# Final layer norm: two of the eight token tiles moved from the Vector engine to the Scalar and GpSimd engines

A Trainium2 kernel in raw Bass, reviewed for correctness before it was run.

## The reference

~~~python
import jax, jax.numpy as jnp
from jax import lax
import numpy as np
D_MODEL = 1024
BATCH = 1
SEQ = 1024
DEPTH = 1
CHUNK = 64
N_META = 16
A_HEADS = 4
A_DK = 128
A_DV = 128
A_WIDTH = A_HEADS * A_DK
B_Q_HEADS = 8
B_KV_HEADS = 2
B_HEAD_DIM = 64
B_GROUP = B_Q_HEADS // B_KV_HEADS
B_WIDTH = B_Q_HEADS * B_HEAD_DIM
B_KV_WIDTH = B_KV_HEADS * B_HEAD_DIM
WINDOW = 128
WINDOW_CHUNKS = WINDOW // CHUNK
ROPE_THETA = 500000.0
ROPE_DIM = B_HEAD_DIM // 4
D_FF = 4 * D_MODEL
LN_EPS = 1e-5
RMS_EPS = 1e-6
ALPHA = (2 * DEPTH) ** 0.25
BETA = (8 * DEPTH) ** -0.25
NEG = -1e30
IN_SEGMENTS = (
    (A_WIDTH, 1.0),
    (A_WIDTH, 1.0),
    (A_HEADS * A_DV, BETA),
    (A_HEADS * A_DV, 1.0),
    (B_WIDTH, 1.0),
    (B_KV_WIDTH, 1.0),
    (B_KV_WIDTH, BETA),
    (D_MODEL, 1.0),
    (D_MODEL, 1.0),
)
IN_COLS = sum(s for s, _ in IN_SEGMENTS)
kernel_name = "hybrid_hgrn2_swa_sink_block"
def layer_norm(x, g, b):
    xf = x.astype(jnp.float32)
    mu = jnp.mean(xf, -1, keepdims=True)
    var = jnp.mean(jnp.square(xf - mu), -1, keepdims=True)
    y = (xf - mu) * lax.rsqrt(var + LN_EPS) * g.astype(jnp.float32) + b.astype(jnp.float32)
    return y.astype(x.dtype)
def partial_rope(x, pos):
    half = ROPE_DIM // 2
    inv = jnp.power(jnp.float32(ROPE_THETA), -jnp.arange(half, dtype=jnp.float32) / half)
    ang = pos.astype(jnp.float32)[:, None] * inv[None, :]
    cos = jnp.cos(ang)[None, :, None, :]
    sin = jnp.sin(ang)[None, :, None, :]
    xr = x[..., :ROPE_DIM].astype(jnp.float32)
    x1, x2 = xr[..., :half], xr[..., half:]
    rot = jnp.concatenate([x1 * cos - x2 * sin, x2 * cos + x1 * sin], -1).astype(x.dtype)
    return jnp.concatenate([rot, x[..., ROPE_DIM:]], -1)
def sink_softmax(s, sink):
    sk = jnp.broadcast_to(sink.astype(jnp.float32)[:, :, None, None], s.shape[:-1] + (1,))
    p = jax.nn.softmax(jnp.concatenate([s, sk], -1), axis=-1)
    return p[..., :-1]
def swa_sink_attention(q, k, v, sink):
    bsz, L = q.shape[0], q.shape[1]
    n_chunks = (L - N_META) // CHUNK
    scale = B_HEAD_DIM ** -0.5
    qg = q.reshape(bsz, L, B_KV_HEADS, B_GROUP, B_HEAD_DIM)
    q_m = qg[:, :N_META]
    q_r = qg[:, N_META:].reshape(bsz, n_chunks, CHUNK, B_KV_HEADS, B_GROUP, B_HEAD_DIM)
    k_m, v_m = k[:, :N_META], v[:, :N_META]
    k_r = k[:, N_META:].reshape(bsz, n_chunks, CHUNK, B_KV_HEADS, B_HEAD_DIM)
    v_r = v[:, N_META:].reshape(bsz, n_chunks, CHUNK, B_KV_HEADS, B_HEAD_DIM)
    s_m = jnp.einsum('bqjgd,bkjd->bjgqk', q_m, k_m).astype(jnp.float32) * scale
    p_m = sink_softmax(s_m, sink)
    o_m = jnp.einsum('bjgqk,bkjd->bqjgd', p_m.astype(v.dtype), v_m)
    o_m = o_m.reshape(bsz, N_META, B_WIDTH)
    def shift(a, w):
        return jnp.concatenate([jnp.zeros_like(a[:, :w]), a[:, :-w]], 1)
    meta_k = jnp.broadcast_to(k_m[:, None], (bsz, n_chunks) + k_m.shape[1:])
    meta_v = jnp.broadcast_to(v_m[:, None], (bsz, n_chunks) + v_m.shape[1:])
    shifts = list(range(WINDOW_CHUNKS - 1, 0, -1))
    k_win = jnp.concatenate([meta_k] + [shift(k_r, w) for w in shifts] + [k_r], 2)
    v_win = jnp.concatenate([meta_v] + [shift(v_r, w) for w in shifts] + [v_r], 2)
    j = jnp.arange(n_chunks)
    valid = jnp.concatenate(
        [jnp.ones((n_chunks, N_META), bool)]
        + [jnp.broadcast_to((j >= w)[:, None], (n_chunks, CHUNK)) for w in shifts]
        + [jnp.ones((n_chunks, CHUNK), bool)], 1)
    s = jnp.einsum('bncjgd,bnkjd->bnjgck', q_r, k_win).astype(jnp.float32) * scale
    s = jnp.where(valid[None, :, None, None, None, :], s, NEG)
    p = sink_softmax(s, sink)
    o_r = jnp.einsum('bnjgck,bnkjd->bncjgd', p.astype(v.dtype), v_win)
    o_r = o_r.reshape(bsz, n_chunks * CHUNK, B_WIDTH)
    return jnp.concatenate([o_m, o_r], 1)
def hgrn2_chunk(state, q, k, v, log_f):
    c = q.shape[1]
    b = jnp.cumsum(log_f, axis=1)
    causal = jnp.tril(jnp.ones((c, c), bool))
    diff = b[:, :, None] - b[:, None, :]
    decay = jnp.exp(jnp.where(causal[None, :, :, None, None], diff, -jnp.inf))
    attn = jnp.einsum('bthk,bshk,btshk->bhts', q, k, decay)
    o = jnp.einsum('bhts,bshv->bthv', attn, v)
    o = o + jnp.einsum('bthk,bhkv->bthv', q * jnp.exp(b), state)
    b_last = b[:, -1]
    k_dec = k * jnp.exp(b_last[:, None] - b)
    new_state = jnp.exp(b_last)[..., None] * state + jnp.einsum('bshk,bshv->bhkv', k_dec, v)
    return new_state, o
def hgrn2_mix(q, k, v, log_f):
    bsz, L = q.shape[0], q.shape[1]
    n_chunks = (L - N_META) // CHUNK
    s0 = jnp.zeros((bsz, A_HEADS, A_DK, A_DV), jnp.float32)
    s_meta, o_meta = hgrn2_chunk(s0, q[:, :N_META], k[:, :N_META], v[:, :N_META], log_f[:, :N_META])
    def to_chunks(a):
        a = a[:, N_META:].reshape(bsz, n_chunks, CHUNK, a.shape[2], a.shape[3])
        return jnp.swapaxes(a, 0, 1)
    def step(s, inp):
        return hgrn2_chunk(s, *inp)
    _, o_r = lax.scan(step, s_meta, (to_chunks(q), to_chunks(k), to_chunks(v), to_chunks(log_f)))
    o_r = jnp.swapaxes(o_r, 0, 1).reshape(bsz, n_chunks * CHUNK, A_HEADS, A_DV)
    return jnp.concatenate([o_meta, o_r], 1)
def hgrn2_branch(q_pre, f_pre, i_in, g_pre, lower_bound, norm_g):
    bsz, L = q_pre.shape[0], q_pre.shape[1]
    q = jax.nn.silu(q_pre.astype(jnp.float32)).reshape(bsz, L, A_HEADS, A_DK)
    lb = lower_bound.reshape(A_HEADS, A_DK)
    f = lb + (1.0 - lb) * jax.nn.sigmoid(f_pre.astype(jnp.float32).reshape(bsz, L, A_HEADS, A_DK))
    k = 1.0 - f
    v = i_in.astype(jnp.float32).reshape(bsz, L, A_HEADS, A_DV)
    o = hgrn2_mix(q, k, v, jnp.log(f))
    o = o * lax.rsqrt(jnp.mean(jnp.square(o), -1, keepdims=True) + RMS_EPS)
    o = o.reshape(bsz, L, A_HEADS * A_DV) * norm_g.astype(jnp.float32)
    o = o * jax.nn.silu(g_pre.astype(jnp.float32))
    return o.astype(q_pre.dtype)
def setup_inputs(seed: int = 0) -> dict:
    key = jax.random.key(seed)
    ks = jax.random.split(key, 20)
    def nrm(k, shape, s):
        return jax.random.normal(k, shape, jnp.float32) * s
    col_scale = jnp.concatenate([jnp.full((n,), s, jnp.float32) for n, s in IN_SEGMENTS])
    return {
        "x": nrm(ks[0], (BATCH, SEQ, D_MODEL), 1.0),
        "meta_tokens": nrm(ks[1], (N_META, D_MODEL), 1.0),
        "ln_emb_g": 1.0 + nrm(ks[2], (D_MODEL,), 0.02),
        "ln_emb_b": nrm(ks[3], (D_MODEL,), 0.02),
        "w_in": nrm(ks[4], (DEPTH, D_MODEL, IN_COLS), D_MODEL ** -0.5) * col_scale,
        "b_gate": nrm(ks[5], (DEPTH, 2 * D_MODEL), 0.02),
        "lb_logits": nrm(ks[6], (DEPTH + 1, A_WIDTH), 0.5),
        "a_norm_g": 1.0 + nrm(ks[7], (DEPTH, A_HEADS * A_DV), 0.02),
        "sink": nrm(ks[8], (DEPTH, B_Q_HEADS), 0.5),
        "w_proj_a": nrm(ks[9], (DEPTH, A_HEADS * A_DV, D_MODEL), (A_HEADS * A_DV) ** -0.5),
        "w_proj_b": nrm(ks[10], (DEPTH, B_WIDTH, D_MODEL), B_WIDTH ** -0.5),
        "w_o": nrm(ks[11], (DEPTH, D_MODEL, D_MODEL), D_MODEL ** -0.5 * BETA),
        "ln1_g": 1.0 + nrm(ks[12], (DEPTH, D_MODEL), 0.02),
        "ln1_b": nrm(ks[13], (DEPTH, D_MODEL), 0.02),
        "w_up": nrm(ks[14], (DEPTH, D_MODEL, D_FF), D_MODEL ** -0.5),
        "w_down": nrm(ks[15], (DEPTH, D_FF, D_MODEL), D_FF ** -0.5 * BETA),
        "ln2_g": 1.0 + nrm(ks[16], (DEPTH, D_MODEL), 0.02),
        "ln2_b": nrm(ks[17], (DEPTH, D_MODEL), 0.02),
    }
def reference(x, meta_tokens, ln_emb_g, ln_emb_b, w_in, b_gate, lb_logits, a_norm_g, sink,
              w_proj_a, w_proj_b, w_o, ln1_g, ln1_b, w_up, w_down, ln2_g, ln2_b):
    bsz = x.shape[0]
    meta = jnp.broadcast_to(meta_tokens.astype(x.dtype)[None], (bsz, N_META, D_MODEL))
    h = layer_norm(jnp.concatenate([meta, x], 1), ln_emb_g, ln_emb_b)
    L = h.shape[1]
    pos = jnp.arange(L, dtype=jnp.int32)
    lower_bounds = jnp.cumsum(jax.nn.softmax(lb_logits.astype(jnp.float32), axis=0), axis=0)
    split_idx = [int(v) for v in np.cumsum([n for n, _ in IN_SEGMENTS])[:-1]]
    for l in range(DEPTH):
        proj = h @ w_in[l]
        a_q, a_f, a_i, a_g, b_q, b_k, b_v, g_a, g_b = jnp.split(proj, split_idx, axis=-1)
        out_a = hgrn2_branch(a_q, a_f, a_i, a_g, lower_bounds[l], a_norm_g[l])
        q = partial_rope(b_q.reshape(bsz, L, B_Q_HEADS, B_HEAD_DIM), pos)
        k = partial_rope(b_k.reshape(bsz, L, B_KV_HEADS, B_HEAD_DIM), pos)
        v = b_v.reshape(bsz, L, B_KV_HEADS, B_HEAD_DIM)
        out_b = swa_sink_attention(q, k, v, sink[l].reshape(B_KV_HEADS, B_GROUP))
        gates = jax.nn.sigmoid((jnp.concatenate([g_a, g_b], -1) + b_gate[l]).astype(jnp.float32)).astype(h.dtype)
        merged = gates[..., :D_MODEL] * (out_a @ w_proj_a[l]) + gates[..., D_MODEL:] * (out_b @ w_proj_b[l])
        h = layer_norm(ALPHA * h + merged @ w_o[l], ln1_g[l], ln1_b[l])
        ff = jnp.square(jax.nn.relu(h @ w_up[l])) @ w_down[l]
        h = layer_norm(ALPHA * h + ff, ln2_g[l], ln2_b[l])
    return h[:, N_META:]
_drawn_inputs = setup_inputs
def setup_inputs(seed=0):
    import zlib
    import numpy as np
    out = dict(_drawn_inputs(seed))
    spreads = {}
    factors = {'meta_tokens': 5.953,
     'b_gate': 8.0,
     'lb_logits': 5.724,
     'a_norm_g': 25.968,
     'sink': 200.0,
     'ln1_g': 2.776,
     'ln2_g': 23.454,
     'ln2_b': 23.53,
     'w_proj_b': 11.345,
     'ln1_b': 6.706}
    for name, (base, spread) in spreads.items():
        noise = np.random.default_rng([zlib.crc32(name.encode()), seed]).standard_normal(out[name].shape)
        drawn = base * np.exp(spread * noise) if base else spread * noise
        out[name] = __import__('jax').numpy.asarray(drawn.astype(out[name].dtype))
    for name, factor in factors.items():
        out[name] = (out[name] * factor).astype(out[name].dtype)
    return out
~~~

## The kernel before

This version passed the check below.

Parts that the change does not touch are left out, as marked.

~~~python
import numpy as np
import concourse.bass as bass
from concourse import mybir
P = 128
D = 1024
T = 1024
META = 16
CHUNK = 64
TA = T + META
NT = T // P
KT = D // P
HEADS = 4
QH = 8
FF = 4096
NBLK = 8
FT = FF // NBLK // P
HALF = 512
LN_EPS = 1e-5
RMS_EPS = 1e-6
ALPHA = 2.0 ** 0.25
SCALE = 64 ** -0.5
TINY = 1e-19
NEG = -1e30
LEVELS = [32, 16, 8, 4, 2, 1]
NL = len(LEVELS)
LVW = NL * CHUNK // 2
KD, QE = NL, NL + 1
SLOTS = 8
F_CUTS = [0, 348, 694, TA]
N_FU = 3 * HEADS
C_Q, C_F, C_I, C_G, C_BQ, C_BK, C_GATE = 0, 512, 1024, 1536, 2048, 2560, 2816
F32 = mybir.dt.float32
F32R = mybir.dt.float32r
ALU = mybir.AluOpType
ACT = mybir.ActivationFunctionType
AX = mybir.AxisListType.X
N_C = 22
N_D = N_C + 2 * NT
N_E = N_D + 8
N_F = N_E + 8
SLOT_GA, SLOT_GB = 6, 7
WO_UNITS = [(0, 0), (1, 0), (0, 1), (1, 1)] + [(t, c) for t in range(2, NT) for c in range(2)]
class Tally:
    def __init__(self, sem):
        self.sem, self.n, self.var, self.per = sem, 0, None, 0
    def now(self):
        return self.n if self.var is None else self.n + self.var * self.per
    def begin(self, var, per):
        self.var, self.per, self.start = var, per, self.n
    def end(self, times):
        assert self.n - self.start == self.per, (self.n - self.start, self.per)
        self.n = self.start + self.per * times
        self.var = None
def build(nc, x, meta_tokens, ln_emb_g, ln_emb_b, w_in, b_gate, lb_logits, a_norm_g, sink, w_proj_a,
          w_proj_b, w_o, ln1_g, ln1_b, w_up, w_down, ln2_g, ln2_b, c_ident, c_mask, c_rope, out):
# ... lines 56 to 63 left out
    def internal(name, shape):
        return nc.dram_tensor(name, shape, F32, kind="Internal").ap()
# ... lines 66 to 73 left out
    limit = 229344
    def sb(name, shape, dt=F32, at=None):
        o = base[0] if at is None else at
        nbytes = 4 * int(np.prod(shape[1:]))
        t = nc.alloc_sbuf_tensor_at(name, shape, dt, offset=o)
        if at is None:
            base[0] = (o + nbytes + 31) // 32 * 32
        assert o + nbytes <= limit, (name, o + nbytes)
# ... lines 82 to 85 left out
    mT_hi = sb("mT_hi", [P, KT, T], F32R, at=R1)
    mT_lo = sb("mT_lo", [P, KT, T], F32R, at=R1 + 4 * KT * T)
    u_hi = sb("u_hi", [P, FT, T], F32R, at=R1)
    u_lo = sb("u_lo", [P, FT, T], F32R, at=R1 + 4 * FT * T)
    y = sb("y", [P, NT, D], F32, at=R1 + 8 * FT * T)
    w_hi = sb("w_hi", [P, SLOTS, D], F32R)
    RL = base[0]
    w_lo = sb("w_lo", [P, SLOTS, D], F32R)
    w_raw = sb("w_raw", [P, SLOTS, D], F32, at=RL)
    ident = sb("ident", [P, P])
    lbl = sb("lbl", [P, 2, HEADS])
    lbe = sb("lbe", [P, 2, HEADS])
    lbm = sb("lbm", [P, HEADS])
    lb = sb("lb", [P, HEADS])
    oml = sb("oml", [P, HEADS])
    noml = sb("noml", [P, HEADS])
    normg = sb("normg", [P, HEADS])
    bgate = sb("bgate", [P, 2, KT])
    sinks = sb("sinks", [P, QH])
    negsink = sb("negsink", [P, QH])
    stats = sb("stats", [P, 2, 2, 6])
    mv = sb("mv", [P, 2, 2])
    rstd = sb("rstd", [P, 2, 2])
    neghalf = sb("neghalf", [P, 4])
    yscale = sb("yscale", [P, NBLK])
    R2 = base[0] = (base[0] + 31) // 32 * 32
    xb = sb("xb", [P, 3, D])
    lng = sb("lng", [P, D])
    lnb = sb("lnb", [P, D])
    fst = sb("fst", [P, HEADS, TA])
    st = sb("st", [P, 6, HALF])
    sg = sb("sg", [P, 2, HALF])
    qtm = sb("qtm", [P, 2, HALF])
    A_end = base[0]
    ktm = sb("ktm", [P, 4, 2, 2, 64], at=R2)
    kTs = sb("kTs", [P, 4, 2, P], at=R2 + 4096)
    vst = sb("vst", [P, 4, P], at=R2 + 8192)
    rope = sb("rope", [P, NT + 1, 2, 8], at=R2 + 10240)
    rtmp = sb("rtmp", [P, 4, QH * 8], at=R2 + 10240 + 576)
    scanmask = sb("scanmask", [P, TA], at=R2 + 12288)
    kmeta = sb("kmeta", [P, HEADS, META], at=R2 + 12288 + 4160)
    dmeta = sb("dmeta", [P, HEADS, META], at=R2 + 12288 + 4416)
    vmeta = sb("vmeta", [META, HALF])
    vmb = sb("vmb", [P, HALF])
    zero = sb("zero", [P, P])
    pin = sb("pin", [P, 3, HALF])
    S0 = sb("S0", [P, HEADS, P])
    kwin = sb("kwin", [P, 2, 2, META + P])
    vwin = sb("vwin", [P, 2, P])
    C_keep = base[0]
    base[0] = R2
    X = sb("X", [P, NL + 2, HALF])
# ... lines 138 to 176 left out
    RE = base[0]
# ... lines 178 to 192 left out
    us = sb("us", [P, 2, HALF])
    l2g = sb("l2g", [P, D], at=RE)
    l2b = sb("l2b", [P, D], at=RE + 4096)
    ps_guard = nc.psum_tensor("ps", [P, 8, HALF], F32)
    ps = ps_guard.__enter__()
    names = {}
    def sem(name):
        names[name] = nc.semaphore(name)
        return names[name].__enter__()
    x_in = [sem(f"x_in{i}") for i in range(3)]
    tab_in = sem("tables_in")
    small_in = sem("small_tables_in")
    rope_in = sem("rope_in")
    h_saved = [sem(f"h_saved{i}") for i in range(3)]
    st_saved = [sem(f"stage_saved{i}") for i in range(6)]
    kv_saved = [sem(f"kv_saved{i}") for i in range(4)]
    pad_saved = sem("pads_saved")
    b_saved = sem("b_saved")
    vmb_in = sem("vmeta_blocks_in")
    w_landed = [sem(f"w_landed{i}") for i in range(SLOTS)]
    qkb_in, v_in, g_in, q_in, vw_in = sem("qkb_in"), sem("v_in"), sem("g_in"), sem("qT_in"), sem("vwin_in")
    mask_in = sem("masks_in")
    gate_saved = [sem(f"gate_saved{i}") for i in range(2)]
    oa_saved, ob_saved = sem("oa_saved"), sem("ob_saved")
    mix_in = [sem(f"mix_in{i}") for i in range(4)]
    gt_in = [sem(f"gt_in{i}") for i in range(2)]
    hb_in = [sem(f"hb_in{i}") for i in range(3)]
    h1_saved = [sem(f"h1_saved{i}") for i in range(3)]
    l1_in, y_in, l2_in, out_saved = sem("ln1_in"), sem("y_in"), sem("ln2_in"), sem("out_saved")
    w_split = sem("w_split")
    pool_const, pool_rstd, pool_D, pool_probm, pool_orms = (sem("pool_const"), sem("pool_rstd"), sem("pool_D"),
                                                            sem("pool_probm"), sem("pool_orms"))
    pool_seq = sem("pool_seq")
    pool_passed, act_passed, pe_passed = sem("pool_passed"), sem("act_passed"), sem("pe_passed")
    pe_hT, pe_tm, pe_cm, pe_qT, pe_kT, pe_meta = (sem("pe_hT"), sem("pe_tm"), sem("pe_cm"),
                                                         sem("pe_qT"), sem("pe_kT"), sem("pe_meta"))
    pe_lv, pe_kdT, pe_gate, pe_U, pe_sc, pe_o, pe_PT, pe_PV, pe_oT, pe_obT = (
        sem(n) for n in ("pe_levels", "pe_kdT", "pe_gate", "pe_U", "pe_scores", "pe_o", "pe_probT", "pe_PV", "pe_oT",
                         "pe_obT"))
    pe_mix, pe_wo, pe_h1T, pe_up, pe_down = (sem("pe_mix"), sem("pe_wo"), sem("pe_h1T"), sem("pe_up"), sem("pe_down"))
    act_whi, dve_wlo = sem("act_w_hi"), sem("dve_w_lo")
    act_lb, act_hi, act_tm, act_cm, act_qT, act_kT, act_ln, act_meta = (
        sem(n) for n in ("act_lb", "act_hT_hi", "act_tm", "act_cm", "act_qT", "act_kT", "act_ln",
                         "act_meta"))
    act_kdT, act_gate, act_prob, act_es, act_E, act_E7, act_dec, act_o, act_PT, act_ob = (
        sem(n) for n in ("act_kdT", "act_gate", "act_prob", "act_sinkexp", "act_E", "act_E_qe", "act_decay", "act_o",
                         "act_probT", "act_ob"))
    act_mixhi, act_sig, act_mhi, act_h1hi, act_ur, act_uhi = (sem(n) for n in (
        "act_mix_hi", "act_sig", "act_m_hi", "act_h1T_hi", "act_relu", "act_u_hi"))
    dve_seq = sem("dve_seq")
    dve_const, dve_lb, dve_stats, dve_h, dve_lo, dve_rope, dve_krope, dve_k, dve_f, dve_scan, dve_meta, dve_kdm, \
        dve_silu = (sem(n) for n in ("dve_const", "dve_lb", "dve_stats", "dve_h", "dve_hT_lo", "dve_rope",
                                     "dve_krope", "dve_k", "dve_f", "dve_scan", "dve_metasub", "dve_kdmeta",
                                     "dve_silu"))
    dve_prod, dve_A, dve_S, dve_nb, dve_osum, dve_X, dve_Xq, dve_on, dve_oa, dve_ob, dve_snk = (
        sem(n) for n in ("dve_prod", "dve_A", "dve_S", "dve_negmax", "dve_osum", "dve_X", "dve_X_qe", "dve_on",
                         "dve_oa", "dve_ob", "dve_sink"))
    dve_mixlo, dve_m, dve_mlo, dve_r, dve_h1, dve_h1lo, dve_us, dve_ulo, dve_y, dve_out = (
        sem(n) for n in ("dve_mix_lo", "dve_m", "dve_m_lo", "dve_r", "dve_h1", "dve_h1T_lo", "dve_usq",
                         "dve_u_lo", "dve_y", "dve_out"))
    def seen(eng, s, v):
        if not (isinstance(v, int) and v <= 0):
            eng.wait_ge(s, v)
    def passed(eng, s, v):
        if not isinstance(v, int):
            eng.sem_inc(s, 1)
    def kview(w, cols, k0=0, kn=KT):
# ... lines 260 to 271 left out
    for c in (C_F, C_Q, C_G):
        a_granules += [kview(w_in, cols(c + P * j, P)) for j in range(4)]
    assert len(a_granules) == N_C
    def a_slot_free(n):
        m = n - SLOTS
# ... lines 277 to 285 left out
    def st_all_saved(eng, before):
        for i in range(6):
            eng.wait_ge(st_saved[i], 16 * len(range(i, before, 6)))
    def h1_all_saved(eng):
        for i in range(3):
            eng.wait_ge(h1_saved[i], 16 * len(range(i, NT, 3)))
    @block.sync
    def _(sp):
# ... lines 294 to 456 left out
        def load_block(b, prior):
            for f in range(FT):
                if prior is None:
                    sp.wait_ge(pe_wo, 2 * NT - 1)
                else:
                    sp.wait_ge(pe_up, 8 * prior + FT + f + 1)
                load_weights(w_up[:, bass.ds(HALF * b + P * f, P)].rearrange("(k p) n -> p k n", p=P), f, 8
                             ).then_inc(w_landed[f], 16)
            for c in range(2):
                for g in range(2):
                    s = 4 + 2 * c + g
                    if prior is None:
                        sp.wait_ge(pe_wo, 2 * NT)
                    else:
                        sp.wait_ge(pe_down, 16 * prior + 15 + c)
                    load_weights(w_down[bass.ds(HALF * b + 2 * P * g, 2 * P), HALF * c:HALF * (c + 1)]
                                 .rearrange("(k p) n -> p k n", p=P), s, 2).then_inc(w_landed[s], 16)
        load_block(0, None)
        sp.wait_ge(pe_wo, 2 * NT)
        h1_all_saved(sp)
        sp.dma_start(y[:, :, :], h1_d.rearrange("t p n -> p t n")).then_inc(y_in, 16)
        with sp.Fori(0, NBLK - 1) as i:
            load_block(i + 1, i)
        sp.wait_ge(dve_ulo, 8 * NBLK)
        sp.wait_ge(act_uhi, 8 * NBLK)
        sp.dma_start(l2g[:, :], ln2_g[0].partition_broadcast(P)).then_inc(l2_in, 16)
        sp.dma_start(l2b[:, :], ln2_b[0].partition_broadcast(P)).then_inc(l2_in, 16)
        for t in range(NT):
            sp.wait_ge(dve_out, t + 1)
            sp.dma_start(out[P * t:P * (t + 1), :], y[:, t, :]).then_inc(out_saved, 16)
        sp.wait_ge(out_saved, 16 * NT)
    landed_before_D = [48] * 6 + [16 * (2 + NT)] * 2
    @block.gpsimd
    def _(pool):
        seq = Tally(pool_seq)
        def link(ins):
            ins.then_inc(pool_seq, 1)
            seq.n += 1
            pool.wait_ge(pool_seq, seq.now())
        def split(n, s, uses):
            pool.wait_ge(w_landed[s], uses)
            passed(pool, pool_passed, uses)
            nc.gpsimd.tensor_scalar(w_hi[:, s, :], w_raw[:, s, :], 1.0, 1.0, ALU.mult, ALU.mult).then_inc(w_split, 1)
            pool.wait_ge(w_split, 2 * n + 1)
            nc.gpsimd.tensor_tensor(w_lo[:, s, :], w_raw[:, s, :], w_hi[:, s, :].bitcast(F32), ALU.subtract
                                    ).then_inc(w_split, 1)
        def inv_sqrt(dst, src, eps, rows, scale=1.0):
            link(nc.gpsimd.tensor_scalar(dst, src, scale, eps, ALU.mult, ALU.add))
            return nc.gpsimd.tensor_tensor(dst, dst, neghalf[0:rows, 0:dst.shape[1]], ALU.pow)
        link(nc.gpsimd.memset(neghalf[:, :], -0.5))
        nc.gpsimd.memset(zero[:, :], 0.0).then_inc(pool_const, 1)
        def low_part(n):
            pool.wait_ge(act_whi, n + 1)
            nc.gpsimd.tensor_tensor(w_lo[:, n, :], w_raw[:, n, :], w_hi[:, n, :].bitcast(F32), ALU.subtract
                                    ).then_inc(w_split, 6 if n == 2 else 2)
        for t in range(NT + 1):
            rows = P if t < NT else META
            pool.wait_ge(dve_stats, t + 1)
            if t >= 2:
                pool.wait_ge(dve_h, t - 1)
            inv_sqrt(rstd[0:rows, t % 2, 0:1], mv[0:rows, t % 2, 1:2], LN_EPS, rows).then_inc(pool_rstd, 1)
            if t == 0:
                low_part(2)
            elif t == 1:
                low_part(3)
            elif t < 6:
                split(t + 2, t + 2, 16)
        for n in range(SLOTS, N_C):
            split(n, n % SLOTS, 16 * (n // SLOTS + 1))
        def decays(p, first):
            pool.wait_ge(qkb_in, 16 * (p + 1))
            if first:
                pool.wait_ge(dve_scan, 4)
                pool.wait_ge(pe_kT, NT + 1)
                pool.wait_ge(vmb_in, 16 * QH)
                for i in range(4):
                    pool.wait_ge(kv_saved[i], 64)
            else:
                pool.wait_ge(pe_lv, p)
                pool.wait_ge(pe_kdT, p)
            for n, h in enumerate(LEVELS):
                b = pin[:, 2, :].rearrange("p (q h) -> p q h", h=2 * h)
                d = X[:, n, :].rearrange("p (q h) -> p q h", h=2 * h)
                mid = b[:, :, h - 1:h].to_broadcast([P, HALF // (2 * h), h])
                nc.gpsimd.tensor_tensor(d[:, :, 0:h], mid, b[:, :, 0:h], ALU.subtract).then_inc(pool_D, 1)
                nc.gpsimd.tensor_tensor(d[:, :, h:2 * h], b[:, :, h:2 * h], mid, ALU.subtract).then_inc(pool_D, 1)
            b = pin[:, 2, :].rearrange("p (q h) -> p q h", h=CHUNK)
            nc.gpsimd.tensor_tensor(X[:, KD, :].rearrange("p (q h) -> p q h", h=CHUNK),
                                    b[:, :, CHUNK - 1:CHUNK].to_broadcast([P, 2 * HEADS, CHUNK]), b, ALU.subtract
                                    ).then_inc(pool_D, 1)
        def pair(p, last):
            if not last:
                decays(p + 1, False)
            pool.wait_ge(act_prob, 2 * p + 2)
            seen(pool, pe_PT, 3 * p)
            passed(pool, pool_passed, p)
            nc.gpsimd.tensor_scalar(probm[:, :].rearrange("p (h m) -> p h m", m=META), prob[:, :, 0:META], 1.0, 1.0,
                                    ALU.mult, ALU.mult).then_inc(pool_probm, 1)
            if not last:
                split(N_C + 2 * p + 2, SLOT_GA, 16 * (p + 4))
            pool.wait_ge(pool_const, 1)
            pool.wait_ge(dve_osum, p + 1)
            seen(pool, dve_on, p)
            passed(pool, pool_passed, p)
            inv_sqrt(orms[:, :], osum[:, :], RMS_EPS, P, 1.0 / P).then_inc(pool_orms, 1)
            if not last:
                split(N_C + 2 * p + 3, SLOT_GB, 16 * (p + 4))
        split(N_C, SLOT_GA, 48)
        split(N_C + 1, SLOT_GB, 48)
        decays(0, True)
        pair(0, False)
        seq.begin(None, 0)
        with pool.Fori(0, NT - 2) as i:
            seq.begin(i, 1)
            pair(i + 1, False)
        seq.end(NT - 2)
        pair(NT - 1, True)
        for j in range(8):
            split(N_D + j, j, landed_before_D[j] + 32)
        for j in range(8):
            split(N_E + j, j, landed_before_D[j] + 48)
        def block_split(b, s0=0):
            for s in range(s0, 8):
                split(N_F + 8 * b + s, s, landed_before_D[s] + 64 + 16 * b)
        for t in range(NT):
            if t == NT - 1:
                for s in range(2):
                    split(N_F + s, s, landed_before_D[s] + 64)
            pool.wait_ge(dve_r, t + 1)
            inv_sqrt(rstd[:, t % 2, 0:1], mv[:, t % 2, 1:2], LN_EPS, P).then_inc(pool_rstd, 1)
        block_split(0, 2)
        with pool.Fori(0, NBLK - 1) as i:
            block_split(i + 1)
        for t in range(NT):
            pool.wait_ge(dve_r, NT + t + 1)
            inv_sqrt(rstd[:, t % 2, 0:1], mv[:, t % 2, 1:2], LN_EPS, P).then_inc(pool_rstd, 1)
    @block.tensor
    def _(pe):
        def mm(o, lhsT, rhs, start, stop):
            return nc.tensor.matmul(o, lhsT, rhs, start=start, stop=stop, skip_group_check=True)
        def gemm_w_stationary(o, s, k_of, moving_hi, moving_lo, ks, first=True, last=True):
            ins = None
            for n, k in enumerate(ks):
                a, z = first and n == 0, last and n == len(ks) - 1
                wh, wl = slot(w_hi, s, k_of)[:, k, :], slot(w_lo, s, k_of)[:, k, :]
                mm(o, wh, moving_hi(k), a, False)
                mm(o, wh, moving_lo(k), False, False)
                ins = mm(o, wl, moving_hi(k), False, z)
            return ins
        def gemm_w_moving(o, s0, per, still_hi, still_lo, nk, as_split=False, midway=None):
            ins = None
            for k in range(nk):
                s, kk = s0 + k // per, k % per
                if midway and k == nk - 4:
                    midway()
                if as_split and kk == 0:
                    if s < 2:
                        pe.wait_ge(dve_wlo, s + 1)
                    else:
                        pe.wait_ge(w_split, 2 * (s + 1))
                wh, wl = slot(w_hi, s, per)[:, kk, :], slot(w_lo, s, per)[:, kk, :]
# ... lines 618 to 633 left out
        def h_part(part, t):
            rows = P if t < NT else META
            return lambda k: part[:, k, P * t:P * t + rows]
        def token_unit(u, t, s0, per, n, width, midway=None):
            rows = P if t < NT else META
            if u >= 2:
# ... lines 640 to 647 left out
        for t in range(NT + 1):
            pe.wait_ge(act_hi, t + 1)
            pe.wait_ge(dve_lo, t + 1)
            token_unit(t, t, 0, 2, 4, HALF, midway=(lambda: transpose_h(t + 1)) if t < NT else None)
        def transpose_q(t):
            pe.wait_ge(dve_rope, t + 1)
# ... lines 654 to 673 left out
        for t in range(NT + 1):
            token_unit(17 + t, t, 0, 4, 10, 256)
            if t == 0:
                transpose_q(NT - 1)
            elif t >= 2:
                transpose_k(t - 2)
        def channel_unit(u, n, lo, hi):
# ... lines 681 to 684 left out
        for u in range(N_FU):
            if u < 2:
                pe.wait_ge(act_tm, 25 + u)
            elif u >= 4:
                pe.wait_ge(act_cm, u - 3)
            channel_unit(u, 10 + u // 3, F_CUTS[u % 3], F_CUTS[u % 3 + 1])
# ... lines 691 to 903 left out
    def _(act):
# ... lines 905 to 933 left out
        for t in range(NT + 1):
# ... lines 935 to 946 left out
            if t == 2:
                act.wait_ge(dve_lb, 1)
                fn(lbe[:, :, :], lbl[:, :, :], ACT.Exp).then_inc(act_lb, 1)
        def qT_out(t):
            act.wait_ge(pe_qT, t + 1)
# ... lines 952 to 1007 left out
        for hd in range(HEADS):
            act.wait_ge(dve_f, hd + 1)
            fn(fst[:, hd, :], fst[:, hd, :], ACT.Ln).then_inc(act_ln, 1)
        def silu_sigmoid(v):
            act.wait_ge(pe_cm, N_FU - 8 + v + 1)
            seen(act, dve_silu, v - 9)
            fn(sg[:, v % 2, :], ps[:, v % 4, :], ACT.Sigmoid).then_inc(act_cm, 1)
            if v >= 9:
                w = v - 1
                save_st(16 + w, head_tokens(0 if w < 16 else 4, w // 2 % 4, w % 2), dve_silu, w - 7)
        def exp_decays(p):
            act.wait_ge(pool_D, 13 * (p + 1))
            fn(X[:, 0:NL + 1, :], X[:, 0:NL + 1, :], ACT.Exp).then_inc(act_E, 1)
        def exp_qe(p):
            act.wait_ge(qkb_in, 16 * (p + 1))
            seen(act, pe_o, p)
            fn(X[:, QE, :], pin[:, 2, :], ACT.Exp).then_inc(act_E7, 1)
        def chunk_decay(p):
            seen(act, dve_S, 2 * p)
            b = pin[:, 2, :].rearrange("p (h c n) -> p h c n", h=HEADS, c=2)
            fn(decay[:, :, :], b[:, :, :, CHUNK - 1], ACT.Exp).then_inc(act_dec, 1)
        for v in range(8, 24):
            silu_sigmoid(v)
# ... lines 1031 to 1035 left out
            if v == 12:
                act.wait_ge(dve_meta, 1)
                fn(dmeta[:, :, :], dmeta[:, :, :], ACT.Exp).then_inc(act_meta, 1)
            if v == 16:
                act.wait_ge(pe_meta, 1)
# ... lines 1041 to 1049 left out
        def gate_out(p, u):
# ... lines 1051 to 1054 left out
            passed(act, act_passed, p)
            fn(gst[:, H, :], ps[:, H, :], ACT.Identity, bias=bgate[:, a, bass.ds(p, 1)]).then_inc(act_gate, 1)
        def save_gate(p, u):
            a, H = divmod(u, 2)
# ... lines 1059 to 1064 left out
        def pair(p, first, last):
# ... lines 1066 to 1069 left out
            for g in range(2):
                act.wait_ge(dve_nb, 2 * p + g + 1)
                if not first:
                    act.wait_ge(pool_probm, p)
                    act.wait_ge(dve_ob, p)
                for hh in range(4):
                    h = 4 * g + hh
                    bank, off = 2 + 2 * g + hh % 2, 256 * (hh // 2)
                    ins = fn(prob[:, h, :], ps[:, bank, off:off + META + P], ACT.Exp, bias=negmax[:, h:h + 1],
                             scale=SCALE, accum_out=rowsum[:, h:h + 1])
                ins.then_inc(act_prob, 1)
            save_gate(p, 0)
            act.wait_ge(dve_snk, one)
            fn(sinkexp[:, :], sinkexp[:, :], ACT.Exp).then_inc(act_es, 1)
            if not last:
                exp_decays(p + 1)
            gate_out(p, 1)
            act.wait_ge(pe_o, one)
            copy(o_sb[:, :, :].rearrange("p h n -> p (h n)"), ps[:, 7, :]).then_inc(act_o, 1)
            save_gate(p, 1)
            if not last:
                exp_qe(p + 1)
            gate_out(p, 2)
            if not last:
                chunk_decay(p + 1)
            for g in range(2):
# ... lines 1096 to 1121 left out
        for n in range(16):
            act.wait_ge(gt_in[n % 2], 16 * (n // 2 + 1))
            fn(gt[:, n % 2, :, :], gt[:, n % 2, :, :], ACT.Sigmoid).then_inc(act_sig, 1)
            if n >= 1:
                m_high(n - 1)
# ... lines 1127 to 1133 left out
            b0 = 4 + 2 * (t % 2)
            if t == NT - 1:
                act.wait_ge(h1_saved[2], 32)
            copy(h1T_hi[:, t, :, :],
                 ps[:, b0:b0 + 2, :].rearrange("p b (k n) -> p (b k) n", n=P)).then_inc(act_h1hi, 1)
        def u_high(b, u):
            H, f = divmod(u, FT)
            act.wait_ge(dve_us, 8 * b + u + 1)
            copy(u_hi[:, f, HALF * H:HALF * (H + 1)], us[:, u % 2, :]).then_inc(act_uhi, 1)
        def ff_block(b, first):
            for u in range(2 * FT):
                act.wait_ge(pe_up, 8 * b + u + 1)
                if not (first and u < 2):
                    act.wait_ge(dve_us, 8 * b + u - 1)
                elif u == 0:
                    h1_all_saved(act)
                    act.wait_ge(dve_h1, NT)
                fn(ur[:, u % 2, :], ps[:, u % 4, :], ACT.Relu).then_inc(act_ur, 1)
                if u >= 1:
                    u_high(b, u - 1)
            u_high(b, 2 * FT - 1)
        ff_block(0, True)
        with act.Fori(1, NBLK) as i:
            ff_block(i, False)
    @block.vector
    def _(dve):
        seq = Tally(dve_seq)
        V = nc.vector
        def mark(ins):
            ins.then_inc(dve_seq, 1)
            seq.n += 1
        def settle():
            dve.wait_ge(dve_seq, seq.now())
        def link(ins):
            mark(ins)
            settle()
        def norm(t_, mean, r, g, b):
            link(V.scalar_tensor_tensor(t_, t_, mean, g, ALU.subtract, ALU.mult))
            return V.scalar_tensor_tensor(t_, t_, r, b, ALU.mult, ALU.add)
        def row_stats(t, tile, rows=P):
            mark(V.bn_stats(stats[0:rows, t % 2, 0, :], tile[:, 0:HALF]))
            link(V.bn_stats(stats[0:rows, t % 2, 1, :], tile[:, HALF:D]))
            return V.bn_aggr(mv[0:rows, t % 2, :], stats[0:rows, t % 2, :, :].rearrange("p a b -> p (a b)"))
        def stats_x(t):
            rows = P if t < NT else META
            dve.wait_ge(x_in[t % 3], 16 * (t // 3 + 1))
            row_stats(t, xb[0:rows, t % 3, :], rows).then_inc(dve_stats, 1)
        def norm_x(t):
            rows = P if t < NT else META
            dve.wait_ge(pool_rstd, t + 1)
            tile = xb[0:rows, t % 3, :]
            norm(tile, mv[0:rows, t % 2, 0:1], rstd[0:rows, t % 2, 0:1], lng[0:rows, :], lnb[0:rows, :]
                 ).then_inc(dve_h, 1)
        def hT_low(t):
# ... lines 1188 to 1202 left out
        for t in range(NT + 1):
# ... lines 1204 to 1213 left out
            if t == 2:
# ... lines 1215 to 1217 left out
                V.tensor_tensor(lbl[:, 1, :], lbl[:, 1, :], lbm[:, :], ALU.subtract).then_inc(dve_lb, 1)
                link(V.tensor_scalar(negsink[:, :], sinks[:, :], -1.0, None, ALU.mult))
            if t == 4:
                dve.wait_ge(act_lb, 1)
                link(V.tensor_tensor(lbm[:, :], lbe[:, 0, :], lbe[:, 1, :], ALU.add))
                link(V.reciprocal(lbm[:, :], lbm[:, :]))
                mark(V.tensor_tensor(lb[:, :], lbe[:, 0, :], lbm[:, :], ALU.mult))
                link(V.tensor_tensor(oml[:, :], lbe[:, 1, :], lbm[:, :], ALU.mult))
                mark(V.tensor_scalar(noml[:, :], oml[:, :], -1.0, None, ALU.mult))
        dve.wait_ge(dve_h, NT + 1)
        link(V.memset(scanmask[:, :], 1.0))
        link(V.memset(scanmask[:, 0:T + 1:CHUNK], 0.0))
        def rotate(t, rows, heads, nh):
# ... lines 1231 to 1237 left out
            mark(V.tensor_tensor(x1, tmp[0], tmp[1], ALU.subtract))
            return V.tensor_tensor(x2, tmp[2], tmp[3], ALU.add)
        dve.wait_ge(rope_in, 16)
        for t in range(NT):
# ... lines 1242 to 1251 left out
        for hd in range(HEADS):
            o, no = oml[:, hd:hd + 1], noml[:, hd:hd + 1]
            for H in range(2):
# ... lines 1255 to 1257 left out
                st_free(dve, idx)
                V.tensor_scalar(st[:, idx % 6, :], fst[:, hd, HALF * H:HALF * (H + 1)], no, o, ALU.mult, ALU.add
                                ).then_inc(dve_k, 1)
            mark(V.tensor_scalar(kmeta[:, hd, :], fst[:, hd, T:TA], no, o, ALU.mult, ALU.add))
            dve.wait_ge(dve_k, 2 * hd + 2)
            settle()
            link(V.tensor_scalar(fst[:, hd, :], fst[:, hd, :], o, lb[:, hd:hd + 1], ALU.mult, ALU.add))
            V.tensor_scalar(fst[:, hd, :], fst[:, hd, :], TINY, None, ALU.max).then_inc(dve_f, 1)
        for hd in range(HEADS):
            dve.wait_ge(act_ln, hd + 1)
            V.tensor_tensor_scan(fst[:, hd, :], scanmask[:, :], fst[:, hd, :], 0.0, ALU.mult, ALU.add
                                 ).then_inc(dve_scan, 1)
        dve.wait_ge(dve_scan, HEADS)
# ... lines 1271 to 1310 left out
        def pair(p, first, last):
# ... lines 1312 to 1345 left out
            dve.wait_ge(dve_nb, 2 * p + 2)
            V.tensor_tensor(sinkexp[:, :], sinks[:, :], negmax[:, :], ALU.add).then_inc(dve_snk, 1)
            dve.wait_ge(act_o, one)
            link(V.tensor_tensor(osq[:, :, :], o_sb[:, :, :], o_sb[:, :, :], ALU.mult))
            V.tensor_reduce(osum[:, :], osq[:, :, :], AX, ALU.add).then_inc(dve_osum, 1)
            dve.wait_ge(pe_o, one)
            dve.wait_ge(pe_U, 2 * p + 2)
            dve.wait_ge(dve_S, 2 * p + 1)
            new_state(p, 1, S1, S0, 6)
            if not last:
                with_qk(p + 1)
            dve.wait_ge(pool_orms, one)
# ... lines 1358 to 1361 left out
            dve.wait_ge(act_prob, 2 * p + 2)
            link(V.tensor_tensor(rden[:, :], rowsum[:, :], sinkexp[:, :], ALU.add))
            link(V.reciprocal(rden[:, :], rden[:, :]))
            if last:
# ... lines 1366 to 1378 left out
        with dve.Fori(0, NT - 2) as i:
            seq.begin(i, per_pair)
            pair(i + 1, False, False)
        seq.end(NT - 2)
        pair(NT - 1, False, True)
        for n in range(16):
# ... lines 1385 to 1393 left out
            link(V.tensor_tensor(t2[:, :], ps[:, 2 * (n % 4) + 1, :], gt[:, n % 2, 1, :], ALU.mult))
            V.tensor_tensor(t1[:, :], t1[:, :], t2[:, :], ALU.add).then_inc(dve_m, 1)
            dve.wait_ge(act_mhi, n + 1)
            hs = slice(HALF * H, HALF * (H + 1))
# ... lines 1398 to 1401 left out
        for t in range(NT):
# ... lines 1403 to 1407 left out
            banks = ps[:, 2 * (t % 2):2 * (t % 2) + 2, :].rearrange("p b n -> p (b n)")
            link(V.scalar_tensor_tensor(hb[:, :], hb[:, :], ALPHA, banks, ALU.mult, ALU.add))
            row_stats(t, hb[:, :]).then_inc(dve_r, 1)
            dve.wait_ge(pool_rstd, NT + 1 + t + 1)
            dve.wait_ge(dve_r, t + 1)
            norm(hb[:, :], mv[:, t % 2, 0:1], rstd[:, t % 2, 0:1], l1g[:, :], l1b[:, :]).then_inc(dve_h1, 1)
            dve.wait_ge(act_h1hi, t + 1)
            b0 = 4 + 2 * (t % 2)
# ... lines 1416 to 1425 left out
        def y_out(t):
            dve.wait_ge(pool_rstd, NT + 1 + NT + t + 1)
            dve.wait_ge(dve_r, NT + t + 1)
            norm(y[:, t, :], mv[:, t % 2, 0:1], rstd[:, t % 2, 0:1], l2g[:, :], l2b[:, :]).then_inc(dve_out, 1)
        def ff_block(b, first, last):
            for u in range(2 * FT):
                dve.wait_ge(act_ur, 8 * b + u + 1)
                if not (first and u < 2):
                    dve.wait_ge(act_uhi, 8 * b + u - 1)
                    dve.wait_ge(dve_ulo, 8 * b + u - 1)
                V.scalar_tensor_tensor(us[:, u % 2, :], ps[:, u % 4, :], 0.0, ur[:, u % 2, :], ALU.max, ALU.mult
                                       ).then_inc(dve_us, 1)
                if u >= 1:
                    u_low(b, u - 1)
            u_low(b, 2 * FT - 1)
            if first:
                dve.wait_ge(y_in, 16)
            else:
                dve.wait_ge(dve_y, 16 * b)
            for t in range(NT):
                for c in range(2):
                    n = 2 * t + c
                    dve.wait_ge(pe_down, 16 * b + n + 1)
                    yy = y[:, t, HALF * c:HALF * (c + 1)]
                    V.scalar_tensor_tensor(yy, yy, yscale[:, bass.ds(b, 1)], ps[:, 4 + n % 4, :], ALU.mult, ALU.add
                                           ).then_inc(dve_y, 1)
                if last:
                    dve.wait_ge(dve_y, 16 * b + 2 * t + 2)
                    row_stats(t, y[:, t, :]).then_inc(dve_r, 1)
                    if t == 0:
                        dve.wait_ge(l2_in, 32)
                    else:
                        y_out(t - 1)
            if last:
                y_out(NT - 1)
        ff_block(0, True, False)
        with dve.Fori(1, NBLK - 1) as i:
            ff_block(i, False, False)
        ff_block(NBLK - 1, False, True)
    block_guard.__exit__(None, None, None)
    for g in names.values():
        g.__exit__(None, None, None)
    ps_guard.__exit__(None, None, None)
_INS = ["x", "meta_tokens", "ln_emb_g", "ln_emb_b", "w_in", "b_gate", "lb_logits", "a_norm_g", "sink", "w_proj_a",
        "w_proj_b", "w_o", "ln1_g", "ln1_b", "w_up", "w_down", "ln2_g", "ln2_b"]
def constants():
    ident = np.eye(P, dtype=np.float32)
    s = np.arange(P)[:, None] % CHUNK
    parts = []
    for h in LEVELS:
        t = np.arange(CHUNK)[None, :]
        t = t[:, (t[0] // h) % 2 == 1]
        parts.append((s // (2 * h) == t // (2 * h)) & (s // h % 2 == 0))
    parts.append(s == np.arange(CHUNK)[None, :])
    mask = np.concatenate(parts, 1).astype(np.float32)
    half = 8
# ... lines 1482 to 1484 left out
    pos[:META, NT] = np.arange(META)
    ang = pos[:, :, None].astype(np.float32) * inv[None, None, :].astype(np.float32)
    rope = np.stack([np.cos(ang), np.sin(ang)], 2).astype(np.float32)
    return {"c_ident": ident, "c_mask": mask, "c_rope": rope}
def kernel(**inputs):
# ... lines 1490 to 1494 left out
    args = {n: nc.dram_tensor(f"in_{n}", a.shape, mybir.dt.from_np(a.dtype), kind="ExternalInput").ap()
            for n, a in arrays.items()}
    out = nc.dram_tensor("out_0", (1, T, D), F32, kind="ExternalOutput").ap()
# ... lines 1498 to 1501 left out
~~~

## The change

In the last feed-forward block the Vector engine both accumulates `y` and normalises every tile, so it is the busy engine at the tail. The change gives tiles 3 and 6 (`LN2_OFF`) to idle engines. GpSimd forms `-mean` and `rstd`, Scalar subtracts the mean and multiplies by `rstd`, and GpSimd then multiplies by `l2g` and adds `l2b`. Sync stores these two tiles on a new `pool_out` count and the other six on the reduced `dve_out` count.

~~~diff
--- before.py
+++ after.py
@@ -25,8 +25,9 @@
 NL = len(LEVELS)
 LVW = NL * CHUNK // 2
 KD, QE = NL, NL + 1
 SLOTS = 8
+LN2_OFF = (3, 6)
 F_CUTS = [0, 348, 694, TA]
 N_FU = 3 * HEADS
 C_Q, C_F, C_I, C_G, C_BQ, C_BK, C_GATE = 0, 512, 1024, 1536, 2048, 2560, 2816
 F32 = mybir.dt.float32
@@ -106,8 +107,9 @@
     stats = sb("stats", [P, 2, 2, 6])
     mv = sb("mv", [P, 2, 2])
     rstd = sb("rstd", [P, 2, 2])
     neghalf = sb("neghalf", [P, 4])
+    negmean = sb("negmean", [P, 2])
     yscale = sb("yscale", [P, NBLK])
     R2 = base[0] = (base[0] + 31) // 32 * 32
     xb = sb("xb", [P, 3, D])
     lng = sb("lng", [P, D])
@@ -221,16 +223,17 @@
     l1_in, y_in, l2_in, out_saved = sem("ln1_in"), sem("y_in"), sem("ln2_in"), sem("out_saved")
     w_split = sem("w_split")
     pool_const, pool_rstd, pool_D, pool_probm, pool_orms = (sem("pool_const"), sem("pool_rstd"), sem("pool_D"),
                                                             sem("pool_probm"), sem("pool_orms"))
-    pool_seq = sem("pool_seq")
+    pool_seq, pool_negmean, pool_out = sem("pool_seq"), sem("pool_negmean"), sem("pool_out")
     pool_passed, act_passed, pe_passed = sem("pool_passed"), sem("act_passed"), sem("pe_passed")
     pe_hT, pe_tm, pe_cm, pe_qT, pe_kT, pe_meta = (sem("pe_hT"), sem("pe_tm"), sem("pe_cm"),
                                                          sem("pe_qT"), sem("pe_kT"), sem("pe_meta"))
     pe_lv, pe_kdT, pe_gate, pe_U, pe_sc, pe_o, pe_PT, pe_PV, pe_oT, pe_obT = (
         sem(n) for n in ("pe_levels", "pe_kdT", "pe_gate", "pe_U", "pe_scores", "pe_o", "pe_probT", "pe_PV", "pe_oT",
                          "pe_obT"))
     pe_mix, pe_wo, pe_h1T, pe_up, pe_down = (sem("pe_mix"), sem("pe_wo"), sem("pe_h1T"), sem("pe_up"), sem("pe_down"))
+    act_norm = sem("act_norm")
     act_whi, dve_wlo = sem("act_w_hi"), sem("dve_w_lo")
     act_lb, act_hi, act_tm, act_cm, act_qT, act_kT, act_ln, act_meta = (
         sem(n) for n in ("act_lb", "act_hT_hi", "act_tm", "act_cm", "act_qT", "act_kT", "act_ln",
                          "act_meta"))
@@ -481,9 +484,12 @@
         sp.wait_ge(act_uhi, 8 * NBLK)
         sp.dma_start(l2g[:, :], ln2_g[0].partition_broadcast(P)).then_inc(l2_in, 16)
         sp.dma_start(l2b[:, :], ln2_b[0].partition_broadcast(P)).then_inc(l2_in, 16)
         for t in range(NT):
-            sp.wait_ge(dve_out, t + 1)
+            if t in LN2_OFF:
+                sp.wait_ge(pool_out, LN2_OFF.index(t) + 1)
+            else:
+                sp.wait_ge(dve_out, len([i for i in range(t + 1) if i not in LN2_OFF]))
             sp.dma_start(out[P * t:P * (t + 1), :], y[:, t, :]).then_inc(out_saved, 16)
         sp.wait_ge(out_saved, 16 * NT)
     landed_before_D = [48] * 6 + [16 * (2 + NT)] * 2
     @block.gpsimd
@@ -588,9 +594,21 @@
         with pool.Fori(0, NBLK - 1) as i:
             block_split(i + 1)
         for t in range(NT):
             pool.wait_ge(dve_r, NT + t + 1)
+            if t in LN2_OFF:
+                nc.gpsimd.tensor_scalar(negmean[:, t % 2:t % 2 + 1], mv[:, t % 2, 0:1], -1.0, None, ALU.mult
+                                        ).then_inc(pool_negmean, 1)
             inv_sqrt(rstd[:, t % 2, 0:1], mv[:, t % 2, 1:2], LN_EPS, P).then_inc(pool_rstd, 1)
+            if t in LN2_OFF:
+                pool.wait_ge(act_norm, 2 * LN2_OFF.index(t) + 2)
+                pool.wait_ge(l2_in, 32)
+                mult = nc.gpsimd.tensor_tensor(y[:, t, :], y[:, t, :], l2g[:, :], ALU.mult)
+                mult.then_inc(pool_seq, 1)
+                seq.n += 1
+            if t - 1 in LN2_OFF:
+                pool.wait_ge(pool_seq, seq.now())
+                nc.gpsimd.tensor_tensor(y[:, t - 1, :], y[:, t - 1, :], l2b[:, :], ALU.add).then_inc(pool_out, 1)
     @block.tensor
     def _(pe):
         def mm(o, lhsT, rhs, start, stop):
             return nc.tensor.matmul(o, lhsT, rhs, start=start, stop=stop, skip_group_check=True)
@@ -1154,8 +1172,14 @@
             u_high(b, 2 * FT - 1)
         ff_block(0, True)
         with act.Fori(1, NBLK) as i:
             ff_block(i, False)
+        for i, t in enumerate(LN2_OFF):
+            act.wait_ge(pool_negmean, i + 1)
+            fn(y[:, t, :], y[:, t, :], ACT.Identity, bias=negmean[:, t % 2:t % 2 + 1]).then_inc(act_norm, 1)
+            act.wait_ge(pool_rstd, NT + 1 + NT + t + 1)
+            act.wait_ge(act_norm, 2 * i + 1)
+            fn(y[:, t, :], y[:, t, :], ACT.Copy, scale=rstd[:, t % 2, 0:1]).then_inc(act_norm, 1)
     @block.vector
     def _(dve):
         seq = Tally(dve_seq)
         V = nc.vector
@@ -1453,9 +1477,9 @@
                     dve.wait_ge(dve_y, 16 * b + 2 * t + 2)
                     row_stats(t, y[:, t, :]).then_inc(dve_r, 1)
                     if t == 0:
                         dve.wait_ge(l2_in, 32)
-                    else:
+                    elif t - 1 not in LN2_OFF:
                         y_out(t - 1)
             if last:
                 y_out(NT - 1)
         ff_block(0, True, False)
~~~

## The check

The check is the build for the chip, then a run in the instruction-level simulator with its race detector on. The run must end, and the outputs must be finite and agree with the reference within bounds. The ways it can end:

A. it passes
B. a data race: two accesses to the same memory (SBUF, PSUM or DRAM) that nothing orders, a PSUM bank conflict among them
C. a semaphore race: a wait that different increments can meet, or an increment or clear that is not ordered with a wait and can change what the wait sees
D. deadlock or hang: instructions wait on each other for ever, whether the build finds the cycle, the simulator stops, or the run times out
E. NaN or inf turns up in an output or on the way
F. wrong values: finite, but they differ from the reference by more than the check allows
G. a read of memory that was never written or still holds another tile's data, or an access out of bounds
H. the build refuses the kernel: no space, an operand or instruction that the hardware rules do not allow, or a check of the builder such as low-precision accumulation
I. the chip stops the program with an error

## The review, before the run

**What the skipped `y_out` used to order.** `mv` has two slots, indexed by `t % 2`. In the last block the Vector engine runs `row_stats(t)`, whose `bn_aggr` writes `mv[:, t % 2, :]`, and then `y_out(t - 1)`. Besides normalising, `y_out(t)` executes `dve.wait_ge(pool_rstd, NT + 1 + NT + t + 1)`. That was the only proof that GpSimd had finished reading `mv` slot `t % 2` before `row_stats(t + 2)` overwrote it. The guard `elif t - 1 not in LN2_OFF` removes the wait together with the work.

**Tile 3, slot 1.**
- Vector, trip 3: `row_stats(3)` writes slot 1, then `y_out(2)` waits for `pool_rstd >= 20`.
- Vector, trip 4: `row_stats(4)` writes slot 0, and `y_out(3)` is skipped, so the wait for 21 is gone.
- Vector, trip 5: two accumulations that wait on `pe_down`, then a `dve_y` wait, then `row_stats(5)` writes slot 1. Only afterwards does `y_out(4)` wait for 22.
- GpSimd, t = 3: after `dve_r >= NT + 4` it reads `mv[:, 1, 0:1]` for `negmean` and `mv[:, 1, 1:2]` in `inv_sqrt`.

The `bn_aggr` of tile 5 therefore follows only `pool_rstd >= 20`, while the two reads of tile 3 precede increment 21. An indirect path would have to run through PE. The visible Vector waits there are `pe_down`, `dve_y` and `dve_seq`, and the down matmuls depend on weights, `u` and freed banks, not on the closing norm of GpSimd. No such path is apparent. In practice GpSimd probably reads early enough for the values to be right, but nothing enforces it. The Trainium skill's architecture overview says engines are independent processors ordered only by semaphores.

**Tile 6, slot 0.** There is no `row_stats(8)`, so nothing overwrites the slot. Tiles 2, 4 and 5 keep their `y_out` wait ahead of the next use of their slot.

**`rstd`.** GpSimd rewrites slot 1 at t = 5. The reader for tile 3 is now Scalar, and GpSimd waits for `act_norm >= 2` at t = 3, so this is closed. For tiles 0, 1, 2, 4 and 5 the slot is read by `y_out`, which precedes the `dve_r` that GpSimd awaits, and tile 6's is not rewritten.

**`negmean`.** Tile 3 uses column 1 and tile 6 uses column 0, each written once and awaited through `pool_negmean`. Safe.

**`y[:, t, :]`.** Accumulation and statistics precede `dve_r`, which precedes `pool_negmean`, which precedes the first Scalar op. The second Scalar op waits for `act_norm` 1 or 3. The GpSimd multiply waits for 2 or 4, the add waits on `pool_seq`, and the store waits on `pool_out`. Ordered.

**`l2g`, `l2b`.** GpSimd waits for `l2_in >= 32` before its first read. Safe.

**Counts.** `dve_out` waits are 1, 2, 3, 4, 5, 6 for tiles 0, 1, 2, 4, 5, 7, and `pool_out` waits are 1 and 2. `pool_rstd` still rises once per tile. `seq.n` counts the extra multiply, so the next `link` waits for it too.

**Deadlock.** GpSimd raises `pool_negmean` and `pool_rstd` before it waits on `act_norm`, and Scalar needs nothing later. The add for tile 6 runs at t = 7. No cycle.

**Numerics and build.** `(y - mean) * rstd * g + b` in fp32 is equivalent to the old order. `Identity` with a bias operand is already used by `gate_out`. `Copy` with a per-partition scale is new, a small risk. `negmean` takes 32 bytes of SBUF after padding; the omitted layout leaves a little doubt against `limit`. About 150 semaphores are in use, below the 256 on the core, of which some are reserved. Every new operand of GpSimd is in SBUF.

**Least trusted place.** The reuse of `mv[:, 1, :]` by `row_stats(5)` against the GpSimd reads for tile 3.

Chances: A 13%, B 76%, C 2%, D 2%, E 1%, F 1%, G 1%, H 4%, I 0%.

Forecast: B

## The result

The version failed with a data race.

~~~text
RaceCondition: Single-core race (core 0)
WRITE(mv_71) without proper synchronization with prior op READ(mv_71) which is Pool instruction #407, but this WRITE is only synchronized with Pool instructions through #405.
Prior Instruction I-1082 :  PL TensorScalarPtr out=[dt.float32@rstd_72_set+2:[[4, 128], [1, 1]]] in=[dt.float32@mv_71_set+3:[[4, 128], [1, 1]], 1, 0.00001] op0=AluOpType.mult reverse0=False op1=AluOpType.add reverse1=False apply_transpose=False is_tensor_scalar_addr=False is_scalar_tensor_tensor=False is_tensor_tensor_scan=False negate_second_output=False  update:S[pool_seq]++1
Current Instruction I-7285 : DVE BNStatsAggregate wait:S[dve_seq]>=454 out=[dt.float32@mv_71_set+2:[[4, 128], [1, 2]]] in=[dt.float32@stats_70_set+12:[[24, 128], [1, 12]]]  update:S[dve_r]++1
~~~

## The repair

A later version passed the same check. Against the failing version:

~~~diff
--- before.py
+++ after.py
@@ -1469,18 +1469,20 @@
             for t in range(NT):
                 for c in range(2):
                     n = 2 * t + c
                     dve.wait_ge(pe_down, 16 * b + n + 1)
                     yy = y[:, t, HALF * c:HALF * (c + 1)]
                     V.scalar_tensor_tensor(yy, yy, yscale[:, bass.ds(b, 1)], ps[:, 4 + n % 4, :], ALU.mult, ALU.add
                                            ).then_inc(dve_y, 1)
                 if last:
                     dve.wait_ge(dve_y, 16 * b + 2 * t + 2)
+                    if t - 2 in LN2_OFF:
+                        dve.wait_ge(pool_rstd, NT + 1 + NT + t - 1)
                     row_stats(t, y[:, t, :]).then_inc(dve_r, 1)
                     if t == 0:
                         dve.wait_ge(l2_in, 32)
                     elif t - 1 not in LN2_OFF:
                         y_out(t - 1)
             if last:
                 y_out(NT - 1)
         ff_block(0, True, False)
         with dve.Fori(1, NBLK - 1) as i:
~~~

## Why

**The fault.** `mv` holds two slots, chosen by `t % 2`. In the last feed-forward block, Vector's `row_stats(t, y[:, t, :])` ends in a `bn_aggr` that writes `mv[:, t % 2, :]`. GpSimd reads that slot to form `rstd` and, for tiles 3 and 6, `negmean`.

Before the change, every `y_out(t)` ran `dve.wait_ge(pool_rstd, NT + 1 + NT + t + 1)`. That wait served the normalisation. It also held Vector back from writing the slot again until GpSimd had read it. The new guard `elif t - 1 not in LN2_OFF:` removes the call for tile 3, and the wait goes with it.

**Counts.** The first two norms raise `pool_rstd` by 9 and 8, so the closing norm starts from 17.
- Trip 3: `row_stats(3)` writes slot 1, then `y_out(2)` waits for 20.
- Trip 4: `row_stats(4)` writes slot 0. `y_out(3)`, which would have waited for 21, is skipped.
- Trip 5: `row_stats(5)` writes slot 1. `y_out(4)`, with its wait for 22, comes only after this write.

The last proof Vector holds before that write is therefore increment 20, the end of GpSimd's work on tile 2. The other slot reuses are covered. Tiles 0, 1, 2, 4 and 5 keep their `y_out`, and no tile 8 exists to overwrite tile 6.

**The message.** The write goes to `mv_71_set+2` with two elements, which is all of slot 1. The read is `mv_71_set+3`, the variance of slot 1, in the first operation of `inv_sqrt` (multiply by 1, add 0.00001).

Without numbering the waits, GpSimd issues two operations for tile 2, then `negmean`, then this one. If the `pow` of tile 2 is #405, `negmean` is #406 and the reported read is #407, which fits "through #405". The printed read also carries no wait of its own, as expected when `negmean` stands between it and the wait on `dve_r`. By the same count the `negmean` read was unordered too, though the tool names only one read.

**The repair.** All of it is one guarded wait before `row_stats`:

`if t - 2 in LN2_OFF:`
`dve.wait_ge(pool_rstd, NT + 1 + NT + t - 1)`

It fires only at t = 5, where the value is 8 + 1 + 8 + 4 = 21, the increment that tile 3's `pow` carries. That `pow` follows `link`, which waits for the variance read, and `negmean` stands earlier in the same GpSimd stream. Both reads are thus over before the write.

This is a cure: it restores the missing order and hides nothing. It adds no cycle, because in the closing norm the last wait on another engine that GpSimd meets before it raises 21 is the one for `dve_r` 12, which Vector raised at trip 3. The repaired version passed, so the Scalar operations, `negmean`, `pool_out`, the new store waits and the `LN2_OFF` choice were not at fault.

**Not settled.** The failing run does not show whether any value came out wrong. The tie from #407 to tile 3 rests on the count and the absent wait above, since the message prints no trip.

## On a chip

It could do harm: if Vector's statistics for tile 5 landed before GpSimd read slot 1, tile 3 would be normalised with tile 5's variance, or with its mean as well, and nothing in the kernel would report it. This rests on the code and on the Trainium skill's "Trainium Architecture — The Big Picture", which says the engines run in parallel and synchronise only through semaphores. Nothing shown tells how often it would happen; Vector has the accumulations of two more tiles to do in between, so the order may usually come out right.

## The review in hindsight

The review named the fault and the letter. The deciding step was to ask what else the skipped call had done: "The guard `elif t - 1 not in LN2_OFF` removes the wait together with the work." It then followed the waits by number, 20 at trip 3, none at trip 4, and 22 only after the write at trip 5.

The tool's report agrees with that account. The write covers slot 1, the read is slot 1's variance, and the ordering stops two GpSimd instructions short of that read.

The review also looked for an indirect order through PE. Some of those lines are left out, so it could say only that "No such path is apparent". The run bears this out, since the checker found no such order. It singled out slot 1 correctly and gave the reason why tile 6 is safe. No real flaw appears in the step that decided it.

## What to carry to other kernels

When work moves from one engine to another, list the waits that leave with it and ask what each one ordered besides that work. A wait for a result often also proves that the producer has finished reading a buffer that is about to be written again. For a buffer with two slots, check for each moved trip t that the write at t + 2 still waits for the readers of t, with the semaphore values written out.
